# A change to a kernel

A Trainium2 kernel in Tile for eight cores. Each change is traced through the code before it is run; then its result is given, and at the end why.

## The inputs

From the reference program:

~~~python
D_MODEL = 1024
BATCH = 1
SEQ = 512
DEPTH = 1
GRID_W = 64
CTX_LEN = 256
N_MIXERS = 2
EPS = 1e-6
GLA_HEADS = 4
GLA_KDIM = D_MODEL // 2
GLA_VDIM = D_MODEL
GLA_KHEAD = GLA_KDIM // GLA_HEADS
GLA_VHEAD = GLA_VDIM // GLA_HEADS
GLA_GATE_RANK = 16
GLA_GATE_NORM = 16.0
GLA_CHUNK = 64
POOL_WINDOWS = (2, 4, 8, 16)
POOL_GROUP = D_MODEL // len(POOL_WINDOWS)
N_EXPERTS = 16
N_EXPERT_GROUPS = 4
EXPERTS_PER_GROUP = N_EXPERTS // N_EXPERT_GROUPS
TOP_K = 2
D_EXPERT = D_MODEL // 2
kernel_name = 'hybrid_gla_pool_moe_prefix_dit'
_drawn_inputs = setup_float32
def setup_float32(seed: int = 0) -> dict:
    key = jax.random.key(0)
    ks = jax.random.split(key, 24)
    n_gla = len(range(0, DEPTH, N_MIXERS))
    n_pool = len(range(1, DEPTH, N_MIXERS))
    f32 = jnp.float32
    def nrm(k, shape, fan):
        return jax.random.normal(k, shape, f32) * (fan ** -0.5)
    def rnd(k, shape, s):
        return jax.random.normal(k, shape, f32) * s
    return {
        'x': rnd(ks[0], (BATCH, SEQ, D_MODEL), 1.0),
        'c': rnd(ks[1], (BATCH, D_MODEL), 1.0),
        'ctx': rnd(ks[2], (BATCH, CTX_LEN, D_MODEL), 1.0),
        'c_ctx': rnd(ks[3], (D_MODEL,), 1.0),
        'norm1_g': 1.0 + rnd(ks[4], (DEPTH, D_MODEL), 0.02),
        'norm2_g': 1.0 + rnd(ks[5], (DEPTH, D_MODEL), 0.02),
        'w_mod': 0.5 * nrm(ks[6], (DEPTH, D_MODEL, 6 * D_MODEL), D_MODEL),
        'b_mod': rnd(ks[7], (DEPTH, 6 * D_MODEL), 0.02),
        'gla_w_in': nrm(ks[8], (n_gla, D_MODEL, 2 * GLA_KDIM + 2 * GLA_VDIM), D_MODEL),
        'gla_w_gate_a': nrm(ks[9], (n_gla, 2, D_MODEL, GLA_GATE_RANK), D_MODEL),
        'gla_w_gate_b': nrm(ks[10], (n_gla, 2, GLA_GATE_RANK, GLA_KDIM), GLA_GATE_RANK),
        'gla_b_gate': rnd(ks[11], (n_gla, 2, GLA_KDIM), 0.1),
        'gla_norm_g': 1.0 + rnd(ks[12], (n_gla, GLA_VHEAD), 0.02),
        'gla_w_out': nrm(ks[13], (n_gla, GLA_VDIM, D_MODEL), GLA_VDIM),
        'pool_w': nrm(ks[14], (n_pool, len(POOL_WINDOWS), POOL_GROUP, POOL_GROUP), POOL_GROUP),
        'pool_b': rnd(ks[15], (n_pool, len(POOL_WINDOWS), POOL_GROUP), 0.02),
        'pool_scale': 1.0 + rnd(ks[16], (n_pool, D_MODEL), 0.1),
        'w_router': nrm(ks[17], (D_MODEL, N_EXPERTS), D_MODEL),
        'b_router': rnd(ks[18], (N_EXPERTS,), 0.01),
        'w_gate_e': nrm(ks[19], (DEPTH, N_EXPERTS, D_MODEL, D_EXPERT), D_MODEL),
        'w_up_e': nrm(ks[20], (DEPTH, N_EXPERTS, D_MODEL, D_EXPERT), D_MODEL),
        'w_down_e': nrm(ks[21], (DEPTH, N_EXPERTS, D_EXPERT, D_MODEL), D_EXPERT),
        'final_g': 1.0 + rnd(ks[22], (D_MODEL,), 0.02),
    }
def setup_float32(seed=0):
    import zlib
    import numpy as np
    out = dict(_drawn_inputs(seed))
    spreads = {}
    factors = {'c_ctx': 2.894,
     'norm1_g': 3.648,
     'gla_b_gate': 3.54,
     'gla_norm_g': 18.005,
     'final_g': 7.833,
     'norm2_g': 8.0,
     'b_router': 6.634}
    for name, (base, spread) in spreads.items():
        noise = np.random.default_rng([zlib.crc32(name.encode()), seed]).standard_normal(out[name].shape)
        drawn = base * np.exp(spread * noise) if base else spread * noise
        out[name] = jnp.asarray(drawn.astype(out[name].dtype))
    for name, factor in factors.items():
        out[name] = (out[name] * factor).astype(out[name].dtype)
    return out
def setup_inputs():
    return {k: jnp.asarray(v).astype(jnp.bfloat16) for k, v in setup_float32(0).items()}
~~~

## The kernel

This version passes the check below. Parts that the changes do not touch are left out, as marked.

~~~python
import contextlib
import ml_dtypes
import numpy as np
import concourse.bass as bass
from concourse import mybir
F32 = mybir.dt.float32
BF = mybir.dt.bfloat16
U8 = mybir.dt.uint8
I32 = mybir.dt.int32
AF = mybir.ActivationFunctionType
OP = mybir.AluOpType
AX = mybir.AxisListType
ET = mybir.EngineType
GROUPS = [list(range(8))]
EPS = 1e-6
W8 = ("core_a", "core_b", "hbm")
def input_shard_spec():
    return {"w_mod": (None, W8, None), "c": (None, W8), "c_ctx": (W8,)}
def kernel(tc, ins, outs):
    nc = tc.nc
    V, A, P, T, S = nc.vector, nc.scalar, nc.gpsimd, nc.tensor, nc.sync
    out = outs[0]
    with contextlib.ExitStack() as stack:
# ... lines 24 to 29 left out
        def st(shape, dt, name, tag=None):
            return cur[0].tile(shape, dt, name=name, tag=tag or name)
        def et(shape, dt, name, tag=None):
            return early.tile(shape, dt, name=name, tag=tag or name)
        def bank(dt=F32):
            return ps.tile([128, 512] if dt == F32 else [128, 1024], dt, name="bank", tag="bank")
        def block(*outs_):
            cc = blocks.enter_context(
                tc.collective(replica_groups=GROUPS, shared_outs=list(outs_), sems=len(outs_))
            )
            sems = list(cc.sems)
            def send(dst, src, kw):
                r = sems.pop(0)
                n = cc.remote_dma_broadcast_einops(dst, src, remote_sem=r, **kw)
                return lambda: cc.wait_inc(r, n, acquire=[dst])
            return send
        def exchange(*moves):
            send = block(*[m[0] for m in moves])
            for w in [send(*m) for m in moves]:
                w()
            blocks.close()
        blocks = contextlib.ExitStack()
        AG = dict(repeat="R p f -> S p R f")
        A2A = dict(rearrange="R p S f -> S p R f")
        vc = st([128, 2], BF, "vc")
        S.dma_start(out=vc[:, 0:1], in_=ins["c"][0, :].rearrange("(p o) -> p o", o=1))
        A.dma_start(out=vc[:, 1:2], in_=ins["c_ctx"][:].rearrange("(p o) -> p o", o=1))
        wm = st([128, 6144], BF, "wm")
        S.dma_start(out=wm[:, 0:2048], in_=ins["w_mod"][0, :, 0:2048])
        edram = nc.inline_tensor(np.eye(128, dtype=np.float32), name="keye")
        idf_t = st([128, 128], F32, "idf")
        A.dma_start(out=idf_t[:], in_=edram[:, :])
# ... lines 62 to 64 left out
        A.dma_start(out=vb[0:48, :], in_=ins["b_mod"][0, :].rearrange("(k p) -> k p", p=128))
        A.dma_start(out=vb[48:56, :], in_=ins["norm1_g"][0, :].rearrange("(k p) -> k p", p=128))
        A.dma_start(out=vb[56:64, :], in_=ins["norm2_g"][0, :].rearrange("(k p) -> k p", p=128))
        xt = et([128, 6, 1024], BF, "xt")
        S.dma_start(out=xt[:, 2:4, :], in_=ins["x"][0, 0:256, :].rearrange("(t p) d -> p t d", p=128))
        S.dma_start(out=xt[:, 4:6, :], in_=ins["x"][0, 256:512, :].rearrange("(t p) d -> p t d", p=128))
        wcat = et([128, 8, 416], BF, "wcat")
        win = ins["gla_w_in"][0]
        for z in range(2):
            S.dma_start(
                out=wcat[:, :, 16 * z : 16 * z + 16],
                in_=ins["gla_w_gate_a"][0, z].rearrange("(k p) c -> p k c", p=128),
            )
        pid = S.partition_id()
        hd = pid // 2
        half = pid % 2
        onesf_t = st([128, 128], F32, "onesf")
        P.memset(onesf_t[:], 1.0)
        onesf = onesf_t[:]
        idb = st([128, 128], BF, "idb")
        epsb = st([128, 1], F32, "epsb")
        P.memset(epsb[:], EPS)
        oneb = st([128, 1], F32, "oneb")
        P.memset(oneb[:], 1.0)
        wz = st([128, 512], BF, "wz")
        P.memset(wz[:], 0.0)
        def warm(n):
            p = bank()
            for _ in range(n):
                T.matmul(p[:], lhsT=wz[:, 0:128], rhs=wz[:], start=True, stop=True)
        def rsq(o, i, n, scale):
            tmp = st(list(i.shape), F32, n)
            A.activation(tmp[:], i, AF.Ln, bias=epsb[0 : i.shape[0], :], scale=scale)
            A.activation(o, tmp[:], AF.Exp, scale=-0.5)
        cs = st([128, 2], F32, "cs")
        cm = st([128, 2], F32, "cm")
        V.tensor_scalar(cm[:], vc[:], -40.0, None, op0=OP.max)
        A.activation(cs[:], cm[:], AF.Exp, scale=-1.0)
        V.tensor_scalar(cs[:], cs[:], 1.0, None, op0=OP.add)
        V.reciprocal(cs[:], cs[:])
        V.tensor_tensor(cs[:], cs[:], cm[:], OP.mult)
        sc = st([128, 2, 2], BF, "sc")
        V.tensor_copy(sc[:, :, 0], cs[:])
        V.tensor_tensor(sc[:, :, 1], cs[:], sc[:, :, 0], OP.subtract)
        V.tensor_copy(idb[:], idf)
        warm(7)
        pm = bank()
        for b in range(16):
            T.matmul(
# ... lines 114 to 119 left out
        mine1 = st([128, 32], F32, "mine1")
        V.tensor_reduce(mine1[:], pm[:, 0:64].rearrange("p (f h) -> p f h", h=2), axis=AX.X, op=OP.add)
        every1 = st([128, 9, 32], F32, "every1")
        exchange((every1[:, 0:8, :], mine1[:], AG))
        xT = et([128, 8, 768], BF, "xT")
        ssq = st([128, 6], F32, "ssq")
        junk = st([128, 1024], BF, "junk")
        rst = st([128, 6], F32, "rst")
        def xtrans(t):
            pt = bank(dt=BF)
            for k in range(8):
                T.transpose(pt[:, 128 * k : 128 * k + 128], xt[:, t, 128 * k : 128 * k + 128], idb[:])
            return pt
        def xevac(t, pt, e=None):
            o, i = xT[:, :, 128 * t : 128 * t + 128], pt[:].rearrange("p (k c) -> p k c", k=8)
            if e is A:
                A.copy(o, i)
            else:
                V.tensor_copy(o, i)
        def xsq(t):
            A.activation(junk[:], xt[:, t, :], AF.Square, accum_out=ssq[:, t : t + 1])
        warm(2)
        xsq(2)
        xsq(3)
        pts = {t: xtrans(t) for t in (2, 3)}
        xevac(2, pts[2])
        xevac(3, pts[3])
        pv = bank(dt=BF)
        T.transpose(pv[:, 0:64], vb[:], idb[0:64, 0:64])
        vbt = st([128, 64], F32, "vbt")
        pts.update({t: xtrans(t) for t in (4, 5)})
        V.tensor_copy(vbt[:], pv[:, 0:64])
        V.tensor_copy(
            every1[:, 8, :].rearrange("p (b v) -> p b v", v=2), vbt[:, 0:16].unsqueeze(2).to_broadcast([128, 16, 2])
        )
        xevac(4, pts[4])
# ... lines 156 to 160 left out
        S.dma_start(out=gatew[:], in_=mine1[0:1, 0:1])
        S.dma_start(out=wcat[:, :, 32:160], in_=win[:, bass.ds(hd * 128 + 512, 128)].rearrange("(k p) c -> p k c", p=128))
        S.dma_start(out=xt[:, 0:2, :], in_=ins["ctx"][0].rearrange("(t p) d -> p t d", p=128))
        S.dma_start(out=wcat[:, :, 288:416], in_=win[:, bass.ds(hd * 128, 128)].rearrange("(k p) c -> p k c", p=128))
        S.dma_start(out=wcat[:, :, 160:288], in_=win[:, bass.ds(pid * 128 + 1024, 128)].rearrange("(k p) c -> p k c", p=128))
# ... lines 166 to 173 left out
        S.dma_start(out=vb2[0:2, :], in_=ins["gla_b_gate"][0, :, bass.ds(hd * 128, 128)])
        S.dma_start(out=vb2[2:4, :], in_=ins["gla_norm_g"][0].rearrange("(k p) -> k p", p=128))
# ... lines 176 to 180 left out
        S.dma_start(out=selb[:], in_=sbd[:, :])
        tri = (np.arange(128)[None, :] >= np.arange(128)[:, None]).astype(np.float32)
        mdram = nc.inline_tensor(np.concatenate([tri, tri.T], 1).astype(np.uint8), name="kmask")
        msk = st([128, 2, 128], U8, "msk")
        S.dma_start(out=msk[:], in_=mdram[:, :].rearrange("p (a b) -> p a b", a=2))
        wr = st([128, 8, 1024], BF, "wr")
        S.dma_start(out=wr[:], in_=win[:, 2048:3072].rearrange("(k p) c -> p k c", p=128))
        S.dma_start(out=wm[:, 2048:6144], in_=ins["w_mod"][0, :, 2048:6144])
        wo = st([128, 8, 1024], BF, "wo")
        S.dma_start(out=wo[:], in_=ins["gla_w_out"][0].rearrange("(k p) c -> p k c", p=128))
        wrt = st([128, 8, 16], BF, "wrt")
        S.dma_start(out=wrt[:], in_=ins["w_router"].rearrange("(k p) c -> p k c", p=128))
        brt = st([64, 16], BF, "brt")
        S.dma_start(out=brt[:], in_=ins["b_router"][:].partition_broadcast(64))
# ... lines 195 to 202 left out
        S.dma_start(out=dcb[:], in_=ddram[bass.ds(pid, 1)].rearrange("o a b -> (o a) b"))
        tdram = nc.inline_tensor(np.tile((-4.8e-7 * np.arange(16)).astype(np.float32), (64, 1)), name="ktie")
        tie = st([64, 16], F32, "tie")
        S.dma_start(out=tie[:], in_=tdram[:, :])
        brp = st([64, 16], F32, "brp")
        P.tensor_tensor(brp[:], brt[:], tie[:], OP.add)
        fgr = st([128, 128], BF, "fgr")
        S.dma_start(out=fgr[:], in_=ins["final_g"][bass.ds(pid * 128, 128)].partition_broadcast(128))
        w1 = st([128, 4, 8, 256], BF, "w1")
        w3 = st([128, 4, 8, 256], BF, "w3")
        for g in range(4):
            for w, nm in ((w1, "w_gate_e"), (w3, "w_up_e")):
                S.dma_start(
                    out=w[:, g],
                    in_=ins[nm][0, bass.ds(hd + 4 * g, 1), :, bass.ds(half * 256, 256)].rearrange(
                        "o (k p) c -> p (o k) c", p=128
                    ),
                )
        w2 = st([128, 4, 2, 1024], BF, "w2")
        rsq(rst[:, 2:6], ssq[:, 2:6], "rq0", 1.0 / 1024)
        red1 = st([128, 2, 8, 2], F32, "red1")
        V.tensor_reduce(
            red1[:].rearrange("p j k v -> p (j k v)"), every1[:].rearrange("p r f -> p f r"), axis=AX.X, op=OP.add
        )
        ma = st([128, 8, 2], F32, "ma")
        V.scalar_tensor_tensor(
            ma[:], red1[:, 1], 1.0, vbt[:, 48:56].unsqueeze(2).to_broadcast([128, 8, 2]), op0=OP.add, op1=OP.mult
        )
        sh = red1[:, 0]
        gw = [et([128, 8, 2, 2, 16], BF, f"gw{s}") for s in range(2)]
        for s in range(2):
            gt_ = et([128, 8, 32], F32, f"gt{s}")
            g4 = gt_[:].rearrange("p k (z r) -> p k z r", z=2)
            hv = (slice(0, 4), slice(4, 8)) if s == 0 else (slice(0, 8),)
            for v in hv:
                V.tensor_tensor(gt_[:, v], wcat[:, v, 0:32], ma[:, v, s : s + 1].to_broadcast([128, v.stop - v.start, 32]), OP.mult)
            for v in hv:
                V.tensor_copy(gw[s][:, v, :, 0, :], g4[:, v])
            for v in hv:
                V.tensor_tensor(gw[s][:, v, :, 1, :], g4[:, v], gw[s][:, v, :, 0, :], OP.subtract)
        shb = st([128, 8, 2, 2], BF, "shb")
        V.tensor_copy(shb[:, :, :, 0], sh)
        V.tensor_tensor(shb[:, :, :, 1], sh, shb[:, :, :, 0], OP.subtract)
        gz = et([128, 8, 2, 2, 16], BF, "gz")
        P.memset(gz[:], 0.0)
# ... lines 248 to 250 left out
        def rsplit(a, b):
            V.tensor_copy(rhl[:, 0, a:b], rst[:, a:b])
            V.tensor_tensor(rhl[:, 1, a:b], rst[:, a:b], rhl[:, 0, a:b], OP.subtract)
        plo, prb = {}, {}
        def zlow(s, t0, n):
            p = plo.get(s) or bank()
            for k in range(8):
                T.matmul(
                    p[0:64, 0:n],
                    lhsT=gw[s][:, k].rearrange("p z h r -> p (z h r)"),
                    rhs=xT[:, k, t0 : t0 + n],
                    start=(k == 0),
                    stop=(k == 7),
                )
            plo[s] = p
# ... lines 266 to 280 left out
        def modhi(s, a, b, ks=range(8)):
            for k in ks:
                A.activation(wh[s][:, k, a:b], wcat[:, k, 32 + a : 32 + b], AF.Copy, scale=ma[:, k, s : s + 1])
        def modlo(s, a, b, k0=0, k1=8):
            for k in range(k0, k1):
                V.scalar_tensor_tensor(
                    wl[s][:, k, a:b],
                    wcat[:, k, 32 + a : 32 + b],
                    ma[:, k, s : s + 1],
                    wh[s][:, k, a:b],
                    op0=OP.mult,
                    op1=OP.subtract,
                )
        def proj_T(cols, s, t0, n, p=None, ks=range(8)):
            p = p or bank()
            for k in ks:
                for i, w in enumerate((wh[s], wl[s])):
                    T.matmul(
                        p[:, 0:n],
                        lhsT=w[:, k, cols : cols + 128],
                        rhs=xT[:, k, t0 : t0 + n],
                        start=(k == 0 and i == 0),
                        stop=(k == 7 and i == 1),
                    )
            return p
        LAT, CTX = (0, 256, 512), (1, 0, 256)
# ... lines 307 to 314 left out
            T.matmul(
                pb[0:64, 8:12],
                lhsT=gz[:, k].rearrange("p z h r -> p (z h r)"),
                rhs=shb[:, k].rearrange("p a b -> p (a b)"),
                start=(k == 0),
                stop=(k == 7),
            )
        blt = st([64, 4], F32, "blt")
        V.tensor_copy(blt[:], pb[0:64, 8:12])
        blo = st([64, 2], F32, "blo")
        bl2 = blt[:].rearrange("p (v h) -> p v h", h=2)
        V.tensor_tensor(blo[:], bl2[:, :, 0], bl2[:, :, 1], OP.add)
        ptc = [xtrans(0), xtrans(1)]
        xsq(0)
        xsq(1)
        rsq(rst[:, 0:2], ssq[:, 0:2], "rq1", 1.0 / 1024)
        P.tensor_tensor(wh[1][:], wcat[:, :, 32:288], ma[:, :, 1:2].to_broadcast([128, 8, 256]), OP.mult)
        prb[1], plo[1], pk_lat = bank(), bank(), bank()
        proj_T(0, *LAT, p=pk_lat)
        low = et([64, 768], F32, "low")
        lT = et([64, 2, 768], BF, "lT")
        def low1(s, t0, n):
            a, b = t0, t0 + n
            V.tensor_tensor(low[:, a:b], plo[s][0:64, 0:n], rbc[0:64, a:b], OP.mult)
        def low2(s, t0, n):
            a, b = t0, t0 + n
            A.activation(lT[:, 0, a:b], low[:, a:b], AF.Identity, bias=blo[:, s : s + 1])
        def low3(s, t0, n):
            a, b = t0, t0 + n
            V.scalar_tensor_tensor(
                lT[:, 1, a:b], low[:, a:b], blo[:, s : s + 1], lT[:, 0, a:b], op0=OP.add, op1=OP.subtract
            )
        low1(*LAT)
# ... lines 348 to 366 left out
        nbg = st([128, 2], F32, "nbg")
        V.tensor_scalar(nbg[:], vbt2[:, 0:2], -1.0, None, op0=OP.mult)
        pb2 = bank()
        for i, a in enumerate((32, 288)):
# ... lines 371 to 401 left out
        gatez(0, 256, (0, 512))
        gx = et([128, 4, 768], F32, "gx", "xt")
        sp = [gx[:, d] for d in range(2)]
        mz = [gx[:, 2 + d] for d in range(2)]
        def logsig(d):
            for d_, o, n, pz in pzs:
                if d_ == d:
                    A.activation(sp[d][:, o : o + n], pz[:, 0:n], AF.Abs, bias=vbt2[:, d : d + 1])
                    A.activation(mz[d][:, o : o + n], pz[:, 0:n], AF.Relu, bias=nbg[:, d : d + 1], scale=-1.0)
            A.activation(sp[d], sp[d], AF.Exp, scale=-1.0)
            A.activation(sp[d], sp[d], AF.Ln, bias=oneb[:])
        logsig(0)
        pq_lat = proj_T(256, *LAT)
# ... lines 415 to 425 left out
        P.tensor_tensor(wtmp[:], wcat[:, :, 160:288], ma[:, :, 1:2].to_broadcast([128, 8, 128]), OP.mult)
        P.tensor_tensor(wl[1][:, :, 128:256], wtmp[:], wh[1][:, :, 128:256], OP.subtract)
        ppid = P.partition_id()
        own = bass.ds(ppid * 64 + 256, 64)
# ... lines 430 to 439 left out
        P.tensor_copy(hh[:], ho[:])
        P.tensor_tensor(hl[:], ho[:], hh[:], OP.subtract)
        cus, refs, dds, Es = {}, {}, {}, {}
        def gate_scan(d):
            cu = et([128, 769], F32, f"cu{d}")
            P.memset(cu[:, 0:1], 0.0)
            V.tensor_tensor_scan(cu[:, 1:769], mz[d], sp[d], 0.0, op0=OP.add, op1=OP.add)
            cv = cu[:, 1:769] if d == 0 else cu[:, 0:768]
            cus[d] = cv.rearrange("p (c t) -> p c t", t=128)
            ref = st([128, 6], F32, f"ref{d}")
            V.tensor_copy(ref[:], cus[d][:, :, 63] if d == 0 else cus[d][:, :, 64])
            refs[d] = ref
        def gate_rel(d, eng):
            eng.tensor_tensor(
                mz[d].rearrange("p (c t) -> p c t", t=128),
                cus[d],
                refs[d][:].unsqueeze(2).to_broadcast([128, 6, 128]),
                OP.subtract,
            )
            dd = st([128, 5], F32, f"dd{d}")
            eng.tensor_tensor(dd[:], refs[d][:, 1:6], refs[d][:, 0:5], OP.subtract)
            dds[d] = dd
        def gate_clamp(d):
            V.tensor_scalar(mz[d], mz[d], 1280.0, -1280.0, op0=OP.min, op1=OP.max)
        def gate_exp(d):
            m, l = mz[d], sp[d]
            sg = -1.0 / 16 if d == 0 else 1.0 / 16
            la, lb = (256, 768) if d == 0 else (0, 512)
            E = et([128, 512], F32, f"E{d}")
            A.activation(l, m, AF.Exp, scale=-sg)
            A.activation(E[:], m[:, la:lb], AF.Exp, scale=sg)
            A.activation(dds[d][:], dds[d][:], AF.Exp, scale=-1.0 / 16)
            Es[d] = E
        def gate_lat(d):
            E, l = Es[d], sp[d]
            ll = 256 if d == 0 else 0
            V.scalar_tensor_tensor(
                l[:, ll : ll + 512], kr[:, 256:768], bkq[:, 0, 0:1], l[:, ll : ll + 512], op0=OP.add, op1=OP.mult
            )
            V.scalar_tensor_tensor(E[:], qr[:], bkq[:, 1, 0:1], E[:], op0=OP.add, op1=OP.mult)
        def gate_ctx(d):
            cl = 0 if d == 0 else 512
            V.scalar_tensor_tensor(
                sp[d][:, cl : cl + 256], kr[:, 0:256], bkq[:, 0, 1:2], sp[d][:, cl : cl + 256], op0=OP.add, op1=OP.mult
            )
        va = et([128, 6, 128], F32, "va")
        bvb = st([128, 2, 128], F32, "bvb")
        def vmm(p, i, t):
            s = 1 if t < 2 else 0
            for k in range(8):
                for j, w in enumerate((wh[s], wl[s])):
                    T.matmul(
                        p[:, 128 * i : 128 * i + 128],
                        lhsT=xT[:, k, 128 * t : 128 * t + 128],
                        rhs=w[:, k, 128:256],
                        start=(k == 0 and j == 0),
                        stop=(k == 7 and j == 1),
                    )
        def vevac(p, i, t):
            V.scalar_tensor_tensor(
                va[:, t, :],
                p[:, 128 * i : 128 * i + 128],
                rst[:, t : t + 1],
                bvb[:, 1 if t < 2 else 0, :],
                op0=OP.mult,
                op1=OP.add,
            )
# ... lines 507 to 521 left out
        def blk(p):
            return p[:, 0:256].rearrange("p (k t) -> p k t", k=4)
# ... lines 524 to 561 left out
        def scores(d):
            l0 = 256 if d == 0 else 0
            psc = bank()
            for c in range(4):
# ... lines 566 to 575 left out
        def ktrans(d):
            ch = [0, 1, 2, 3, 4] if d == 0 else [5, 4, 3, 2, 1]
            kt = kts[d]
            pk0 = bank()
            p4 = p5[:, 128 * d : 128 * d + 128]
            for i, c in enumerate(ch):
                dst = pk0[:, 128 * i : 128 * i + 128] if i < 4 else p4
                T.transpose(dst, sp[d][:, 128 * c : 128 * c + 128], idf)
            A.copy(kt[:, 0:4, :], pk0[:].rearrange("p (c t) -> p c t", c=4))
            A.copy(kt[:, 4, :], p4)
        def states(d):
            va_idx = [0, 1, 2, 3, 4] if d == 0 else [1, 0, 5, 4, 3]
            pkv = bank()
            kvp = []
            for i in range(5):
                dst = pkv[:, 128 * i : 128 * i + 128] if i < 4 else p5[:, 256 + 128 * d : 384 + 128 * d]
                T.matmul(dst, lhsT=kts[d][:, i, :], rhs=va[:, va_idx[i], 0:128], start=True, stop=True)
                kvp.append(dst)
            U = et([128, 5, 128], F32, f"U{d}", f"cu{d}")
            dd = dds[d]
            dcol = [0, 1, 2, 3, 4] if d == 0 else [4, 3, 2, 1, 0]
            V.tensor_copy(U[:, 0, :], kvp[0])
            for i in range(1, 5):
                V.scalar_tensor_tensor(
                    U[:, i, :], U[:, i - 1, :], dd[:, dcol[i - 1] : dcol[i - 1] + 1], kvp[i], op0=OP.mult, op1=OP.add
                )
                A.activation(Ss[d][:, i - 1, :], U[:, i, :], AF.Copy, scale=dd[:, dcol[i] : dcol[i] + 1])
        p5 = bank()
        scores(0)
# ... lines 605 to 610 left out
        for d in range(2):
            for c in range(4):
                T.matmul(
                    po[:, 128 * c : 128 * c + 128], lhsT=va[:, 2 + c, 0:128], rhs=sco[d][:, c, :], start=(d == 0 and c == 0), stop=False
                )
        for d in range(2):
            for i in range(4):
                c = i if d == 0 else 3 - i
                T.matmul(
                    po[:, 128 * c : 128 * c + 128],
                    lhsT=Ss[d][:, i, :],
                    rhs=Es[d][:, 128 * c : 128 * c + 128],
                    start=False,
                    stop=(d == 1 and i == 3),
                )
        osb = et([128, 512], F32, "osb", "qr")
        osc = float(128 ** -0.5)
        A.activation(osb[:], po[:], AF.Copy, scale=osc)
        oall = st([128, 8, 64], F32, "oall")
        every2 = st([128, 9, 32], F32, "every2")
        send = block(oall[:], every2[:, 0:8, :])
        send(oall[:], osb[:], dict(rearrange="R e (S t) -> S e R t"))()
        V.tensor_copy(every2[:, 8, :], vbt[:, 16:48])
        early_cm.__exit__(None, None, None)
        cur[0] = stack.enter_context(tc.sbuf_pool(name="late", bufs=1, reuse_waits="tile"))
        late = cur[0]
        pr = [bank(), bank()]
        rmm = mmd(pr, wr, [(h, b, k) for bs in (range(0, 4), range(4, 8)) for h in (hh, hl) for b in bs for k in range(8)])
        for m in rmm[0:96]:
            m()
        rr = st([128, 8, 64], F32, "rr")
        sr = st([128, 8, 64], F32, "sr")
        og = st([128, 8, 64], F32, "og")
        osq = st([128, 8, 64], F32, "osq")
        HV = (slice(0, 4), slice(4, 8))
        def sigm(v):
            A.activation(sr[:, v], rr[:, v], AF.Exp, scale=-1.0)
            A.activation(sr[:, v], sr[:, v], AF.Ln, bias=oneb[:])
            A.activation(sr[:, v], sr[:, v], AF.Exp, scale=-1.0)
        V.tensor_scalar(rr[:, HV[0]], blk(pr[0]), -40.0, None, op0=OP.max)
        A.activation(osq[:], oall[:], AF.Square)
        sigm(HV[0])
        oav = oall[:].rearrange("p (h v) t -> p h v t", v=2)
        ogv = og[:].rearrange("p (h v) t -> p h v t", v=2)
        for v in range(2):
            V.tensor_scalar(ogv[:, :, v, :], oav[:, :, v, :], vbt2[:, 2 + v : 3 + v], None, op0=OP.mult)
        V.tensor_tensor(og[:, HV[0]], og[:, HV[0]], rr[:, HV[0]], OP.mult)
        pss = bank()
        oqv = osq[:].rearrange("p (h v) t -> p h v t", v=2)
        for v in range(2):
            T.matmul(pss[:, 0:256].rearrange("p (h t) -> p h t", h=4), lhsT=onesf, rhs=oqv[:, :, v, :], start=(v == 0), stop=(v == 1))
        rsn = st([128, 256], F32, "rsn")
        rsq(rsn[:], pss[:, 0:256], "rqn", 1.0 / 256)
        for m in rmm[96:128]:
            m()
        pm2 = bank()
        for b in range(16, 48):
            T.matmul(
                pm2[:, 2 * b - 32 : 2 * b - 30],
                lhsT=wm[:, 128 * b : 128 * b + 128],
                rhs=sc[:, 0, :],
                start=True,
                stop=True,
            )
        mine2 = st([128, 32], F32, "mine2")
        rsnb = rsn[:].rearrange("p (h t) -> p h t", h=4).unsqueeze(2).to_broadcast([128, 4, 2, 64])
        gt = st([128, 8, 64], F32, "gt")
        gh = st([128, 8, 64], BF, "gth")
        gl = st([128, 8, 64], BF, "gtl")
        for i, v in enumerate(HV):
# ... lines 681 to 685 left out
            if i == 0:
                V.tensor_scalar(rr[:, HV[1]], blk(pr[1]), -40.0, None, op0=OP.max)
                sigm(HV[1])
                V.tensor_reduce(mine2[:], pm2[:, 0:64].rearrange("p (f h) -> p f h", h=2), axis=AX.X, op=OP.add)
                send(every2[:, 0:8, :], mine2[:], AG)()
                blocks.close()
                gatew2 = st([1, 1], F32, "gatew2")
                S.dma_start(out=gatew2[:], in_=mine2[0:1, 0:1])
                for g in range(4):
# ... lines 695 to 699 left out
                    )
            V.tensor_tensor(gl[:, v], gt[:, v], gh[:, v], OP.subtract)
        red2 = st([128, 4, 8], F32, "red2")
        V.tensor_reduce(red2[:].rearrange("p j k -> p (j k)"), every2[:].rearrange("p r f -> p f r"), axis=AX.X, op=OP.add)
        a2 = st([128, 8], F32, "a2")
        V.scalar_tensor_tensor(a2[:], red2[:, 2], 1.0, vbt[:, 56:64], op0=OP.add, op1=OP.mult)
        s2b = st([128, 8, 2], BF, "s2b")
        V.tensor_copy(s2b[:, :, 0], red2[:, 1])
        V.tensor_tensor(s2b[:, :, 1], red2[:, 1], s2b[:, :, 0], OP.subtract)
        shp = st([128, 1], F32, "shp")
        P.tensor_copy(shp[:], red2[:, 1, bass.ds(ppid, 1)])
        py = [bank(), bank()]
# ... lines 712 to 717 left out
            m()
        py = [blk(p) for p in py]
        x1 = st([128, 8, 64], F32, "x1")
        t1 = st([128, 8, 64], F32, "t1")
        t1h = st([128, 8, 64], BF, "t1h")
        t1l = st([128, 8, 64], BF, "t1l")
        sq = st([128, 8, 64], F32, "sq2")
        abv = [a2[:, v].unsqueeze(2).to_broadcast([128, 4, 64]) for v in HV]
        def scaled(i):
            v = HV[i]
            V.tensor_tensor(x1[:, v], py[i], red2[:, 0, v].unsqueeze(2).to_broadcast([128, 4, 64]), OP.mult)
        def added(i):
            v = HV[i]
            V.tensor_tensor(x1[:, v], x1[:, v], xoT[:, v], OP.add)
            P.tensor_tensor(t1[:, v], x1[:, v], abv[i], OP.mult)
            A.activation(sq[:, v], x1[:, v], AF.Square)
        scaled(0)
        added(0)
        scaled(1)
        V.tensor_tensor(t1h[:, HV[0]], x1[:, HV[0]], abv[0], OP.mult)
        added(1)
        V.tensor_tensor(t1h[:, HV[1]], x1[:, HV[1]], abv[1], OP.mult)
        for v in HV:
            V.tensor_tensor(t1l[:, v], t1[:, v], t1h[:, v], OP.subtract)
        x1p = st([128, 8, 128], BF, "x1p")
        P.memset(x1p[:], 0.0)
        P.tensor_copy(x1p[:, :, bass.ds((ppid % 2) * 64, 64)], x1[:])
        pl, pls, plc = bank(), bank(), bank()
        for k in range(8):
            for i in range(2):
                T.matmul(
                    plc[0:64, 0:16],
                    lhsT=s2b[:, k, i : i + 1].to_broadcast([128, 64]),
                    rhs=wrt[:, k, :],
                    start=(k == 0 and i == 0),
                    stop=(k == 7 and i == 1),
                )
        pt2 = [bank(dt=BF), bank(dt=BF)]
        for v in HV:
            for k in range(v.start, v.stop):
                T.matmul(pls[0:64, 0:1], lhsT=sq[:, k, :], rhs=onesf[:, 0:1], start=(k == 0), stop=(k == 7))
            for k in range(v.start, v.stop):
                T.matmul(pl[0:64, 0:16], lhsT=t1h[:, k, :], rhs=wrt[:, k, :], start=(k == 0), stop=False)
            if v.start == 0:
                warm(2)
        for k in range(8):
            T.matmul(pl[0:64, 0:16], lhsT=t1l[:, k, :], rhs=wrt[:, k, :], start=False, stop=(k == 7))
        for k in range(8):
            T.transpose(pt2[k // 4][0:64, 128 * (k % 4) : 128 * (k % 4) + 128], t1h[:, k, :], idb[:])
        cE = st([64, 16], F32, "cE")
        V.tensor_copy(cE[:], plc[0:64, 0:16])
        r2 = st([64, 1], F32, "r2")
        rsq(r2[:], pls[0:64, 0:1], "n2q", 1.0 / 1024)
        hsend = st([64, 8, 128], BF, "hsend")
        pt2 = [p[0:64, 0:512].rearrange("p (k c) -> p k c", k=4) for p in pt2]
        gl_ = st([64, 24], BF, "gl_")
        P.memset(gl_[:], 0.0)
        sg_ = st([64, 16], F32, "sg_")
        V.scalar_tensor_tensor(sg_[:], pl[0:64, 0:16], r2[:], cE[:], op0=OP.mult, op1=OP.add)
        V.tensor_scalar(sg_[:], sg_[:], -80.0, None, op0=OP.max)
        A.activation(sg_[:], sg_[:], AF.Exp, scale=-1.0)
        A.activation(hsend[:, 0:4], pt2[0], AF.Copy, scale=r2[:])
        A.activation(hsend[:, 4:8], pt2[1], AF.Copy, scale=r2[:])
        A.preload_act_table_set("silu_and_others")
        V.tensor_scalar(sg_[:], sg_[:], 1.0, None, op0=OP.add)
        V.reciprocal(sg_[:], sg_[:])
        se = st([64, 16], F32, "se")
        V.tensor_tensor(se[:], sg_[:], brp[:], OP.add)
# ... lines 786 to 790 left out
        gsc = st([64, 4], F32, "gsc")
        V.tensor_reduce(gsc[:], pr6[:], axis=AX.X, op=OP.max)
        gb = st([64, 1], F32, "gb")
        V.tensor_reduce(gb[:], gsc[:], axis=AX.X, op=OP.max)
        V.tensor_scalar(gl_[:, 0:4], gsc[:], gb[:], None, op0=OP.is_ge)
        m1 = st([64, 4], F32, "m1")
        V.tensor_reduce(m1[:], s4, axis=AX.X, op=OP.max)
        e1 = st([64, 4, 4], F32, "e1")
        b4 = lambda ap: ap.unsqueeze(2).to_broadcast([64, 4, 4])
        V.tensor_tensor(e1[:], s4, b4(m1[:]), OP.is_equal)
        V.scalar_tensor_tensor(e1[:], e1[:], -100.0, s4, op0=OP.mult, op1=OP.add)
        m2 = st([64, 4], F32, "m2")
        V.tensor_reduce(m2[:], e1[:], axis=AX.X, op=OP.max)
        hx = st([64, 8, 128], BF, "hx")
        galo = st([64, 8, 4], BF, "galo")
        galt = st([64, 8, 16], BF, "galt")
        hs = [st([128, 8, 258], BF, f"hs{h}") for h in range(2)]
        x1r = st([128, 8, 128], BF, "x1r")
        send = block(hx[:], galo[:], galt[:], hs[0][:], hs[1][:], x1r[:])
        send(hx[:], hsend[:], A2A)()
        send(galo[:], gl_[:, 0:4], AG)()
        V.tensor_tensor(e1[:], s4, b4(m2[:]), OP.is_ge)
        ga = st([64, 16], F32, "ga")
# ... lines 814 to 821 left out
        G = galo[:]
# ... lines 823 to 836 left out
        V.scalar_tensor_tensor(
            ga[:], sg_[:], 1.0, e1[:].rearrange("p g e -> p (g e)"), op0=OP.mult, op1=OP.mult, accum_out=gs[:]
        )
        sl = st([64, 2, 4, 4], F32, "sl")
# ... lines 841 to 846 left out
        V.reciprocal(gs[:], gs[:])
        cnt = st([1, 2, 4], I32, "cnt")
        V.tensor_tensor(sl[:], sl[:], G.rearrange("p (h r) g -> p h r g", h=2), OP.mult)
        V.tensor_scalar(gl_[:, 8:24], ga[:], gs[:], None, op0=OP.mult)
        slot = st([64, 8], F32, "slot")
        V.tensor_reduce(slot[:], sl[:].rearrange("p h r g -> p (h r) g"), axis=AX.X, op=OP.add)
        send(galt[:], gl_[:, 8:24], AG)()
        Pt = st([64, 8, 256], BF, "Pt")
        hsm = st([128, 2, 258], BF, "hsm")
# ... lines 856 to 858 left out
        for h in range(2):
            ph = bank()
            if h:
                V.tensor_scalar(cnt[:, :, 0:2], inc[0:1, :, 4:9:4], 1.0, None, op0=OP.add)
                V.tensor_scalar(cnt[:, :, 2:4], inc[0:1, :, 8:13:4], -1.0, 257.0, op0=OP.mult, op1=OP.add)
            for r in range(4):
                R = 4 * h + r
                V.tensor_scalar(Pt[:, R, :], dcb[:, 128:384], slot[:, R : R + 1], None, op0=OP.is_equal)
                T.matmul(ph[:, 0:256], lhsT=hx[:, R, :], rhs=Pt[:, R, :], start=(r == 0), stop=(r == 3))
            if h:
                warm(2)
            A.activation(hsm[:, h, 1:257], ph[:, 0:256], AF.Identity, bias=shp[:])
            if h == 0:
                send(hs[0][:], hsm[:, 0, :], AG)()
        send(hs[1][:], hsm[:, 1, :], AG)()
        send(x1r[:], xsend[:], A2A)()
        blocks.close()
        gsel = st([64, 8, 16], F32, "gsel")
        V.tensor_tensor(gsel[:], galt[:], dcb[:, 384:400].unsqueeze(1).to_broadcast([64, 8, 16]), OP.mult)
        ghd = st([64, 8], F32, "ghd")
        V.tensor_reduce(ghd[:], gsel[:], axis=AX.X, op=OP.add)
        ghb = st([64, 8], BF, "ghb")
        V.tensor_copy(ghb[:], ghd[:])
# ... lines 882 to 900 left out
        for h in range(2):
            T.move_shape(regs[h], [[(1 if g < 2 else -1, vals[4 * h + g])] for g in range(4)])
        def span(ap, h, g):
            return (ap if g < 2 else ap[:, 257::-1]).shape_from_register(regs[h][g])
        hid = st([128, 2, 2, 258], BF, "hid")
        obs = st([128, 2, 8, 256], BF, "obs")
        rb = st([128, 2, 8, 256], BF, "rb")
        def up(h, f):
            pa, pb_ = bank(), bank()
            for p, w in ((pa, w1), (pb_, w3)):
                for g in (1, 2, 0, 3):
                    for k in range(8):
                        T.matmul(
                            span(p[:, 0:258], h, g),
                            lhsT=w[:, g, k, 128 * f : 128 * f + 128],
                            rhs=span(hs[h][:, k, :], h, g),
                            start=(k == 0),
                            stop=(k == 7),
                        )
            sa = late.tile([128, 258], BF, name="sa", tag="sa", bufs=2)
            A.activation(sa[:], pa[:, 0:258], AF.Silu)
            tb = late.tile([128, 258], BF, name="tb", tag="tb", bufs=2)
            V.tensor_tensor(tb[:], pb_[:, 0:258], gbc[:, h, :], OP.mult)
            V.tensor_tensor(hid[:, h, f, :], tb[:], sa[:], OP.mult)
        def down(h, bs):
            for b in bs:
                p = bank()
                for g in (1, 2, 0, 3):
                    for f in range(2):
                        T.matmul(
                            span(p[:, 0:258], h, g),
                            lhsT=w2[:, g, f, 128 * b : 128 * b + 128],
                            rhs=span(hid[:, h, f, :], h, g),
                            start=(f == 0),
                            stop=(f == 1),
                        )
                g2 = red2[:, 3, b : b + 1]
                if b % 2:
                    V.tensor_scalar(obs[:, h, b, :], p[:, 1:257], g2, None, op0=OP.mult)
                else:
                    A.activation(obs[:, h, b, :], p[:, 1:257], AF.Copy, scale=g2)
        fs = st([128, 2, 2, 128], BF, "fs")
        xs = st([128, 2, 260], BF, "xs")
        fall = st([128, 2, 8, 260], BF, "fall")
        ssq2 = st([128, 2, 2], F32, "ssq2")
        ssf = st([128, 2, 2], F32, "ssf")
        rf = st([128, 2, 2], F32, "rf")
        fo = sb.tile([128, 8, 8, 128], BF, name="fo", tag="wr")
        def sumranks(h):
            for c in range(2):
                pf = bank()
                for r in range(8):
                    T.matmul(
                        pf[:, 0:128],
                        lhsT=rb[:, h, r, 128 * c : 128 * c + 128],
                        rhs=idb[:],
                        start=(r == 0),
                        stop=(r == 7),
                    )
                if c:
                    A.copy(fs[:, h, c], pf[:, 0:128])
                else:
                    V.tensor_copy(fs[:, h, c], pf[:, 0:128])
        def residual(h):
            pu = [bank(), bank()]
            for i in range(2):
                for j in range(2):
                    T.matmul(pu[i][:, 0:128], lhsT=idb[:], rhs=x1r[:, 4 * h + 2 * i + j, :], start=(j == 0), stop=False)
            return pu
        def unsort(h, pu):
            for c in range(2):
                for i in range(2):
                    T.matmul(
                        pu[i][:, 0:128],
                        lhsT=Ps[:, c, 4 * h + 2 * i : 4 * h + 2 * i + 2, :].rearrange("p r t -> p (r t)"),
                        rhs=fs[:, h, c, :],
                        start=False,
                        stop=(c == 1),
                    )
            for i in range(2):
                A.activation(junkA[:], pu[i][:, 0:128], AF.Square, accum_out=ssq2[:, h, i : i + 1])
                V.tensor_tensor(xs[:, h, 128 - 128 * i : 256 - 128 * i], pu[1 - i][:, 0:128], fgr[:], OP.mult)
            V.tensor_copy(xs[:, h, 256:258], ssq2[:, h])
            V.tensor_tensor(xs[:, h, 258:260], ssq2[:, h], xs[:, h, 256:258], OP.subtract)
        def finish(h):
            V.tensor_reduce(
                ssf[:, h], fall[:, h, :, 256:260].rearrange("p s (i r) -> p r s i", i=2), axis=AX.XY, op=OP.add
            )
            rsq(rf[:, h], ssf[:, h], f"rqf{h}", 1.0 / 1024)
            for i, q in ((0, S), (1, A)):
                o = fo[:, 2 * h + i]
                x_ = fall[:, h, :, 128 * i : 128 * i + 128]
                sc1 = rf[:, h, i : i + 1]
                if i:
                    A.activation(o[:, 0:3], x_[:, 0:3], AF.Copy, scale=sc1)
                    V.tensor_scalar(o[:, 3:8], x_[:, 3:8], sc1, None, op0=OP.mult)
                else:
                    V.tensor_scalar(o, x_, sc1, None, op0=OP.mult)
                a = 256 * h + 128 * i
                q.dma_start(out=out[0, a : a + 128, :], in_=o.rearrange("p s d -> p (s d)"))
        junkA = st([128, 128], BF, "junkA")
        up(0, 0)
        up(0, 1)
        send = block(rb[:, 0], fall[:, 0], rb[:, 1], fall[:, 1])
        up(1, 0)
        pp = bank(dt=BF)
        for c in range(2):
            for R in range(8):
                o = (8 * c + R) * 64
                T.transpose(pp[:, o : o + 64], Pt[:, R, 128 * c : 128 * c + 128], idb[0:64, 0:64])
        Ps = st([128, 2, 8, 64], BF, "Ps")
        V.tensor_copy(Ps[:], pp[:].rearrange("p (c r t) -> p c r t", r=8, c=2))
        down(0, range(8))
        send(rb[:, 0], obs[:, 0], A2A)()
        up(1, 1)
        A.preload_act_table_set("natural_log_exp_and_others")
        sumranks(0)
        down(1, range(0, 3))
        unsort(0, residual(0))
        send(fall[:, 0], xs[:, 0], AG)()
        down(1, range(3, 8))
        send(rb[:, 1], obs[:, 1], A2A)()
        warm(6)
        finish(0)
        pu1 = residual(1)
        sumranks(1)
        unsort(1, pu1)
        send(fall[:, 1], xs[:, 1], AG)()
        blocks.close()
        finish(1)
~~~

## The check

Each version is built for the chip and then run in the instruction-level simulator with its race detector on. The run must end, and the outputs must be finite and agree with the reference within bounds. A version can fail by a data race, a semaphore race, a deadlock, NaN or inf, wrong values, a read of memory that it has not written, or a refusal by the build. The simulator fills memory that was never written with NaN and refuses most reads of bytes that still belong to an earlier tile. Tile gives a tile its slot at its first write; tiles of one tag take their slots in the order in which the code first writes them, while other ready work may be reordered; a deadlock over slots is found when the kernel is built. The race detector takes semaphore waits and drains, with what follows from them, as order. Queue order serves between TensorE's matmuls and transposes, except in the row-tile case below; on another engine it does not order a compute instruction's write after an earlier compute instruction's read, whatever the distance. It also counts as data races, when nothing orders them, two engines on one PSUM bank and 32-partition quadrant, reads included; two matmuls from different row tiles of one tiling mode into one bank and quadrant; and two Pool instructions in which different Q7 cores both read or both write the same 16 partitions, the cores being counted from each operand's start partition. A wait on an engine's compute instruction covers its earlier compute instructions. Most reads of SBUF or PSUM bytes last written under another tensor's name are refused, padding included.

## Change 1, to the kernel above

~~~diff
--- before.py
+++ after.py
@@ -82,8 +82,6 @@
         P.memset(onesf_t[:], 1.0)
         onesf = onesf_t[:]
         idb = st([128, 128], BF, "idb")
-        epsb = st([128, 1], F32, "epsb")
-        P.memset(epsb[:], EPS)
         oneb = st([128, 1], F32, "oneb")
         P.memset(oneb[:], 1.0)
         wz = st([128, 512], BF, "wz")
@@ -92,10 +90,13 @@
             p = bank()
             for _ in range(n):
                 T.matmul(p[:], lhsT=wz[:, 0:128], rhs=wz[:], start=True, stop=True)
-        def rsq(o, i, n, scale):
-            tmp = st(list(i.shape), F32, n)
-            A.activation(tmp[:], i, AF.Ln, bias=epsb[0 : i.shape[0], :], scale=scale)
-            A.activation(o, tmp[:], AF.Exp, scale=-0.5)
+        epsb = st([128, 1], F32, "epsb")
+        P.memset(epsb[:], EPS)
+        mhalf = st([128, 4], F32, "mhalf")
+        P.memset(mhalf[:], -0.5)
+        def rsq(o, i):
+            V.tensor_scalar(o, i, EPS, None, op0=OP.add)
+            P.tensor_tensor(o, o, mhalf[0:i.shape[0], 0:i.shape[1]], OP.pow)
         cs = st([128, 2], F32, "cs")
         cm = st([128, 2], F32, "cm")
         V.tensor_scalar(cm[:], vc[:], -40.0, None, op0=OP.max)
@@ -137,7 +138,7 @@
             else:
                 V.tensor_copy(o, i)
         def xsq(t):
-            A.activation(junk[:], xt[:, t, :], AF.Square, accum_out=ssq[:, t : t + 1])
+            A.activation(junk[:], xt[:, t, :], AF.Square, scale=1.0 / 32, accum_out=ssq[:, t : t + 1])
         warm(2)
         xsq(2)
         xsq(3)
@@ -219,7 +220,7 @@
                     ),
                 )
         w2 = st([128, 4, 2, 1024], BF, "w2")
-        rsq(rst[:, 2:6], ssq[:, 2:6], "rq0", 1.0 / 1024)
+        rsq(rst[:, 2:6], ssq[:, 2:6])
         red1 = st([128, 2, 8, 2], F32, "red1")
         V.tensor_reduce(
             red1[:].rearrange("p j k v -> p (j k v)"), every1[:].rearrange("p r f -> p f r"), axis=AX.X, op=OP.add
@@ -327,7 +328,7 @@
         ptc = [xtrans(0), xtrans(1)]
         xsq(0)
         xsq(1)
-        rsq(rst[:, 0:2], ssq[:, 0:2], "rq1", 1.0 / 1024)
+        rsq(rst[:, 0:2], ssq[:, 0:2])
         P.tensor_tensor(wh[1][:], wcat[:, :, 32:288], ma[:, :, 1:2].to_broadcast([128, 8, 256]), OP.mult)
         prb[1], plo[1], pk_lat = bank(), bank(), bank()
         proj_T(0, *LAT, p=pk_lat)
@@ -648,7 +649,7 @@
             A.activation(sr[:, v], sr[:, v], AF.Ln, bias=oneb[:])
             A.activation(sr[:, v], sr[:, v], AF.Exp, scale=-1.0)
         V.tensor_scalar(rr[:, HV[0]], blk(pr[0]), -40.0, None, op0=OP.max)
-        A.activation(osq[:], oall[:], AF.Square)
+        A.activation(osq[:], oall[:], AF.Square, scale=1.0 / 16)
         sigm(HV[0])
         oav = oall[:].rearrange("p (h v) t -> p h v t", v=2)
         ogv = og[:].rearrange("p (h v) t -> p h v t", v=2)
@@ -660,7 +661,9 @@
         for v in range(2):
             T.matmul(pss[:, 0:256].rearrange("p (h t) -> p h t", h=4), lhsT=onesf, rhs=oqv[:, :, v, :], start=(v == 0), stop=(v == 1))
         rsn = st([128, 256], F32, "rsn")
-        rsq(rsn[:], pss[:, 0:256], "rqn", 1.0 / 256)
+        rst_ = st([128, 256], F32, "rst_")
+        A.activation(rst_[:], pss[:, 0:256], AF.Ln, bias=epsb[:])
+        A.activation(rsn[:], rst_[:], AF.Exp, scale=-0.5)
         for m in rmm[96:128]:
             m()
         pm2 = bank()
@@ -730,7 +733,7 @@
             v = HV[i]
             V.tensor_tensor(x1[:, v], x1[:, v], xoT[:, v], OP.add)
             P.tensor_tensor(t1[:, v], x1[:, v], abv[i], OP.mult)
-            A.activation(sq[:, v], x1[:, v], AF.Square)
+            A.activation(sq[:, v], x1[:, v], AF.Square, scale=1.0 / 32)
         scaled(0)
         added(0)
         scaled(1)
@@ -767,7 +770,7 @@
         cE = st([64, 16], F32, "cE")
         V.tensor_copy(cE[:], plc[0:64, 0:16])
         r2 = st([64, 1], F32, "r2")
-        rsq(r2[:], pls[0:64, 0:1], "n2q", 1.0 / 1024)
+        rsq(r2[:], pls[0:64, 0:1])
         hsend = st([64, 8, 128], BF, "hsend")
         pt2 = [p[0:64, 0:512].rearrange("p (k c) -> p k c", k=4) for p in pt2]
         gl_ = st([64, 24], BF, "gl_")
@@ -935,14 +938,16 @@
                             stop=(f == 1),
                         )
                 g2 = red2[:, 3, b : b + 1]
-                if b % 2:
+                if h and b == 7:
+                    A.activation(obs[:, h, b, 0:112], p[:, 1:113], AF.Copy, scale=g2)
+                    V.tensor_scalar(obs[:, h, b, 112:256], p[:, 113:257], g2, None, op0=OP.mult)
+                elif b % 2:
                     V.tensor_scalar(obs[:, h, b, :], p[:, 1:257], g2, None, op0=OP.mult)
                 else:
                     A.activation(obs[:, h, b, :], p[:, 1:257], AF.Copy, scale=g2)
         fs = st([128, 2, 2, 128], BF, "fs")
         xs = st([128, 2, 260], BF, "xs")
         fall = st([128, 2, 8, 260], BF, "fall")
-        ssq2 = st([128, 2, 2], F32, "ssq2")
         ssf = st([128, 2, 2], F32, "ssf")
         rf = st([128, 2, 2], F32, "rf")
         fo = sb.tile([128, 8, 8, 128], BF, name="fo", tag="wr")
@@ -978,26 +983,21 @@
                         stop=(c == 1),
                     )
             for i in range(2):
-                A.activation(junkA[:], pu[i][:, 0:128], AF.Square, accum_out=ssq2[:, h, i : i + 1])
+                A.activation(junkA[:], pu[i][:, 0:128], AF.Square, scale=1.0 / 32, accum_out=xs[:, h, 256:260].bitcast(F32)[:, i : i + 1])
                 V.tensor_tensor(xs[:, h, 128 - 128 * i : 256 - 128 * i], pu[1 - i][:, 0:128], fgr[:], OP.mult)
-            V.tensor_copy(xs[:, h, 256:258], ssq2[:, h])
-            V.tensor_tensor(xs[:, h, 258:260], ssq2[:, h], xs[:, h, 256:258], OP.subtract)
         def finish(h):
             V.tensor_reduce(
-                ssf[:, h], fall[:, h, :, 256:260].rearrange("p s (i r) -> p r s i", i=2), axis=AX.XY, op=OP.add
-            )
-            rsq(rf[:, h], ssf[:, h], f"rqf{h}", 1.0 / 1024)
-            for i, q in ((0, S), (1, A)):
-                o = fo[:, 2 * h + i]
-                x_ = fall[:, h, :, 128 * i : 128 * i + 128]
-                sc1 = rf[:, h, i : i + 1]
-                if i:
-                    A.activation(o[:, 0:3], x_[:, 0:3], AF.Copy, scale=sc1)
-                    V.tensor_scalar(o[:, 3:8], x_[:, 3:8], sc1, None, op0=OP.mult)
-                else:
-                    V.tensor_scalar(o, x_, sc1, None, op0=OP.mult)
-                a = 256 * h + 128 * i
-                q.dma_start(out=out[0, a : a + 128, :], in_=o.rearrange("p s d -> p (s d)"))
+                ssf[:, h], fall[:, h, :, 256:260].bitcast(F32).rearrange("p s i -> p i s"), axis=AX.X, op=OP.add
+            )
+            rsq(rf[:, h], ssf[:, h])
+            for i in range(2):
+                for c in (0, 4):
+                    o = fo[:, 2 * h + i, c : c + 4]
+                    V.tensor_scalar(o, fall[:, h, c : c + 4, 128 * i : 128 * i + 128], rf[:, h, i : i + 1], None, op0=OP.mult)
+                    t = 256 * h + 128 * i
+                    (A if c else S).dma_start(
+                        out=out[0, t : t + 128, 128 * c : 128 * c + 512], in_=o.rearrange("p s d -> p (s d)")
+                    )
         junkA = st([128, 128], BF, "junkA")
         up(0, 0)
         up(0, 1)
~~~

### Trace

1. Hunks in order.
   - H1/H2: `epsb` moves below `warm`. A new `mhalf` [128,4] F32 is filled with -0.5. `rsq(o, i)` becomes a Vector add of EPS followed by a Pool `tensor_tensor` with `OP.pow`; its scratch tile is gone.
   - H3: `xsq` gets `scale=1.0 / 32`.
   - H4/H5: the calls on `rst[:, 2:6]` and `rst[:, 0:2]` lose their scale.
   - H6/H7: `osq` gets `scale=1.0 / 16`. `rsn` is computed by an explicit Ln and Exp through a new `rst_` [128,256] F32.
   - H8/H9: `sq` gets 1/32; the call on `r2` [64,1] reads PSUM `pls`.
   - H10: in `down`, h=1, b=7 is split between ScalarE and VectorE on one PSUM tile. `ssq2` is removed.
   - H11: `unsort` writes the square sum as fp32 into `xs[:, h, 256:260]`.
   - H12: `finish` reads it back as fp32 out of `fall`, scales on VectorE only, and issues four output DMAs of 512 columns per call.

2. `mhalf` shapes. The four calls give `i` shapes [128,4], [128,2], [64,1] and [128,2]. The slices `mhalf[0:i.shape[0], 0:i.shape[1]]` match each, and none exceeds four columns. `P.memset(mhalf[:], -0.5)` writes all of it before the first call in program order, and Tile places the semaphores. The tile sits in the first `cur[0]` pool, as `epsb` does, which later calls in the late phase also read. Bounds and initialisation hold.

3. Is the Pool operation legal? `P.tensor_tensor(o, o, mhalf..., OP.pow)` has `o` equal to `rst`, `r2` or `rf`, all SBUF fp32. The PSUM operand `pls[0:64, 0:1]` is read by `V.tensor_scalar`, not Pool; the Trainium skill's PSUM page states that GpSimd cannot touch PSUM, and here it does not. Whether Pool has `pow` as a two-tensor operation the Trainium skill does not say; the operands are ordinary fp32 of equal shape, so a small open risk remains.

4. Order around `rsq`. VectorE writes `o`, Pool reads and rewrites it in place, then VectorE or ScalarE reads it (`rsplit`, `hsend`, `sg_`, the output scale). Each handoff crosses engines and is tracked on one tile. Within the Pool instruction input and output are the same addresses element for element. All operands start at partition 0, so Pool core k sees the same partitions in each neighbouring Pool instruction. No cross-core overlap arises.

5. Values of the means. Square computes `(scale*x)^2`, so 1/32 gives x²/1024 and 1/16 gives x²/256. `xsq`: the accumulated sum is the mean, EPS is added, and the power -0.5 gives the same quantity as `exp(-0.5*ln(x/1024+eps))`. `osq`: the all-ones matmul sums two v blocks over 128 partitions, 256 terms, giving the mean; Ln with `bias=epsb[:]` adds EPS. `sq`: eight k blocks over 128 partitions, 1024 terms, all through `pls`. `osq` and `sq` feed only those matmuls in the printed lines. Inputs to the power are positive because EPS is added to a sum of squares, so no NaN comes from it.

6. `rst_` takes over the role and size of the old `rqn` scratch, 1024 bytes per partition, in the late pool. Other scratch tiles and `ssq2` vanish, `mhalf` adds a small one. `rst` and `rst_` are different names, hence different tags. No space question arises.

7. `down` at h=1, b=7. ScalarE reads `p[:, 1:113]` into `obs[..., 0:112]` and VectorE reads `p[:, 113:257]` into `obs[..., 112:256]`: 112+144=256, no gap or overlap. Do the two reads collide in one bank? Both cover the same bank and all quadrants, which would count as a race if unordered. Tile's bank tracking serialises any same-bank pair of two engines within a tensor, and `p` is one tile. `unsort` has ScalarE and VectorE reading both `pu` tiles under the same rule. The suspicion closes on that tracking. For b other than 7, or h=0, the parity branch is unchanged. All of `obs[:, 1]` is written before `send(rb[:, 1], obs[:, 1], A2A)`.

8. The fp32 view of `xs`. Row stride is 260 bf16 = 520 bytes. The tail starts at byte 512 for h=0 and 520+512=1032 for h=1; both are multiples of 4, so the fp32 access is aligned. The bitcast makes [128,4] into [128,2]; `[:, i:i+1]` is one fp32, bytes 512..515 for i=0 and 516..519 for i=1. Two trips fill all eight tail bytes. The accumulator output is fp32, the same dtype as `ssq2` was, so no low-precision accumulation is introduced. The other 256 columns come from VectorE: i=0 writes 128:256 from `pu[1]`, i=1 writes 0:128 from `pu[0]`. Every byte of `xs[:, h]` is written before the gather, under the tile `xs`.

9. The gather moves bf16 elements whose pairs are halves of an fp32. Source and destination are both BF, so this is a copy without a cast and the bits survive. Could the low halves look like NaN or inf as bf16? Yes: an exponent field of all ones in the low 16 bits occurs about once in 256, so among 128 partitions × 2 values per core and h some are likely. No arithmetic instruction reads them as bf16: `finish` reads `fall[:, h, :, 256:260].bitcast(F32)`, and scaled columns stop at 256. It would fail only if the check inspects DMA contents by dtype; nothing printed shows that. This is the main residual risk.

10. The fp32 view of `fall`. `fall[:, h, :, 256:260]` has s step 260 bf16, i.e. 130 fp32, even, so the view is exact; base bytes are h·8·520+512, a multiple of 4. Shape [128,8,2] rearranges to [128,2,8], and reducing X sums eight cores into `ssf[:, h]` [128,2]. Index i is the token block, matching `accum_out[..., i]`. The reduce follows `wait_inc(..., acquire=[dst])` on `fall[:, h]`. The old hi/lo sum is replaced by a single exact fp32, so no term is lost.

11. `finish` loops. h=0, i=0, c=0: `fo[:, 0, 0:4]` from `fall[:, 0, 0:4, 0:128]`, out rows 0:128, columns 0:512 on S. c=4: columns 512:1024 on A. Last: h=1, i=1, c=4: `fo[:, 3, 4:8]`, rows 384:512, columns 512:1024. The eight writes tile 512×1024 once. Each DMA reads only its own written half of `fo`. `fo` takes the `wr` slot at its first write in `finish(0)`, long after the `rmm` matmuls read `wr`; the writes of `fo` are now VectorE's alone.

12. Waits and activation tables. No removed line carried an explicit send or wait; the number of collective sends and `sems=` is unchanged. `preload_act_table_set("natural_log_exp_and_others")` is now unneeded by `finish`, and Square and Copy remain the only functions after it. The skill's ScalarE pages say the back end puts a load before an activation that needs one, so a leftover load is harmless.

13. Weighing. No fault follows from the printed lines. The riskiest access is the fp32 accumulator written into the bf16 tail of `xs` and gathered as bf16; it closes with the aligned offsets 512 and 1032 and the matching fp32 read in `finish`. Residual risks are the `pow` on Pool and NaN-looking bf16 halves in flight. The forecast is a pass.

Verdict before the run: it passes the check (chance of passing: 77 in 100).

### Result

The version produced NaN or inf.

~~~text
concourse.bass_interp.WorkerFailure: Worker process crashed during simulation: 1 (exit code 1), 2 (exit code 1), 3 (exit code 1), 4 (exit code 1), 5 (exit code 1), 6 (exit code 1), 7 (exit code 1)
Worker 1 raised bass_rust.NonfiniteError: xs_1418 has 1 nan elements, 0.0030048076923076925%
(The other workers' errors are in this exception's `raised`, and on stderr.)
~~~

## Trying a fix

Step 9 found it. One NaN among xs[:, h]'s 128 × 260 = 33280 elements is 0.0030048 percent: a half-word of the `accum_out` sum, read as bf16 by the gather. `xs` and `fall` must be F32 for the gather, with bf16 views over the columns.

~~~diff
--- before.py
+++ after.py
@@ -947,6 +947,6 @@
                     A.activation(obs[:, h, b, :], p[:, 1:257], AF.Copy, scale=g2)
         fs = st([128, 2, 2, 128], BF, "fs")
-        xs = st([128, 2, 260], BF, "xs")
-        fall = st([128, 2, 8, 260], BF, "fall")
+        xs = st([128, 2, 130], F32, "xs")
+        fall = st([128, 2, 8, 130], F32, "fall")
         ssf = st([128, 2, 2], F32, "ssf")
         rf = st([128, 2, 2], F32, "rf")
@@ -984,9 +984,9 @@
                     )
             for i in range(2):
-                A.activation(junkA[:], pu[i][:, 0:128], AF.Square, scale=1.0 / 32, accum_out=xs[:, h, 256:260].bitcast(F32)[:, i : i + 1])
-                V.tensor_tensor(xs[:, h, 128 - 128 * i : 256 - 128 * i], pu[1 - i][:, 0:128], fgr[:], OP.mult)
+                A.activation(junkA[:], pu[i][:, 0:128], AF.Square, scale=1.0 / 32, accum_out=xs[:, h, 128 + i : 129 + i])
+                V.tensor_tensor(xs[:, h, 64 - 64 * i : 128 - 64 * i].bitcast(BF), pu[1 - i][:, 0:128], fgr[:], OP.mult)
         def finish(h):
             V.tensor_reduce(
-                ssf[:, h], fall[:, h, :, 256:260].bitcast(F32).rearrange("p s i -> p i s"), axis=AX.X, op=OP.add
+                ssf[:, h], fall[:, h, :, 128:130].rearrange("p s i -> p i s"), axis=AX.X, op=OP.add
             )
             rsq(rf[:, h], ssf[:, h])
@@ -994,5 +994,5 @@
                 for c in (0, 4):
                     o = fo[:, 2 * h + i, c : c + 4]
-                    V.tensor_scalar(o, fall[:, h, c : c + 4, 128 * i : 128 * i + 128], rf[:, h, i : i + 1], None, op0=OP.mult)
+                    V.tensor_scalar(o, fall[:, h, c : c + 4, 64 * i : 64 * i + 64].bitcast(BF), rf[:, h, i : i + 1], None, op0=OP.mult)
                     t = 256 * h + 128 * i
                     (A if c else S).dma_start(
~~~

The gather now moves 130 fp32 words per row, the same 520 bytes. The two sums are read at their own dtype, and each packed word takes its exponent from a finite bf16 value, so no NaN appears. Tile sizes, sends and sum precision stay the same. The new risk is the bitcast from F32 to BF, above all as a Vector output; a later fault in `finish` could also have been hidden. Both look small. Chance of passing: 86 in 100.

The patched version passed the check.

The run confirms that an F32 send removes the NaN and that the F32-to-BF views build; it was not run on a chip. The patch only quiets the check: the same 520 bytes per partition move, and the sums were sound. It gives up no part of the change. In the cause, "must be F32" is false: the removed hi/lo split would also have passed finite bf16 values. `pow` on Pool ran only within the whole.

## Why change 1 failed

The rule that decides the case is that the source of a `repeat=` or `rearrange=` send, as `AG` and `A2A` are, is tested for finiteness in the dtype under which the send names it. It comes from the message and from the passing run, in which the same bytes are sent as fp32. In both runs the send's dtype is also the one in which the tile is declared, and the runs do not tell the two apart. Before the change each tail column held a bf16 value of its own: the rounded sum from `V.tensor_copy(xs[:, h, 256:258], ssq2[:, h])`, or the remainder that the next line subtracted.

On a chip the same bytes would be copied without a cast and read back as fp32, so only the checker objects.

The trace in hindsight. Step 9 computed "about once in 256" and said "some are likely", then closed on "No arithmetic instruction reads them as bf16" and "nothing printed shows that". It assumed that a DMA's source escapes the finiteness test. The check as printed fails a version for NaN or inf, and `xs` was declared BF and sent as BF, so with 256 low halves per send on eight cores a hit was nearly certain if sources are tested. Step 13 left it as a residual risk and still forecast a pass.

Step 12 stands: after the preload ScalarE runs only Copy and Square, nothing there needs Ln or Exp any more, and the leftover load is harmless. Steps 8 and 10 recount correctly for the failing version. Step 1 miscounts the hunks: the diff has eleven, and what it calls H12 is the second part of the last one. The patched version keeps the aligned fp32 sums of steps 8 and 10 and changes the dtype that step 9 weighed.

To carry over. When a change packs fp32 bits into a bf16 tile that a remote send then moves, check the dtype under which the send names those bytes: in this simulator a low half can read as NaN, and a tile declared and sent as F32 avoided that here.
